# A change to a kernel

A Trainium2 kernel in raw Bass. Each change is traced through the code before it is run; then its result is given, and at the end why.

## The inputs

From the reference program:

~~~python
D_MODEL = 1024
BATCH = 1
SEQ = 512
DEPTH = 1
DEC_BATCH = 8
DEC_SEQ = 4
PAST_LEN = 1024
PAGE_SIZE = 128
GLA_HEADS = 4
GLA_DK = 64
GLA_DV = 128
GLA_GATE_RANK = 16
GLA_TAU = 16.0
GLA_CHUNK = 16
GLA_WIDTH = GLA_HEADS * GLA_DV
NSA_HEADS = 8
NSA_KV_GROUPS = 2
NSA_REP = NSA_HEADS // NSA_KV_GROUPS
NSA_DH = 64
NSA_WIDTH = NSA_HEADS * NSA_DH
KV_WIDTH = NSA_KV_GROUPS * NSA_DH
CMP_STRIDE = 16
CMP_LEN = 2 * CMP_STRIDE
SEL_BLOCK = 64
SEL_PER = SEL_BLOCK // CMP_STRIDE
SEL_TOP_N = 16
WINDOW = 512
Q_BLOCK = 64
D_FF = 2816
CONV_W = 3
RMS_EPS = 1e-6
BIG = 1e30
IN_SIZES = (GLA_HEADS * GLA_DK, GLA_HEADS * GLA_DK, GLA_WIDTH, GLA_GATE_RANK, GLA_WIDTH,
            NSA_WIDTH, KV_WIDTH, KV_WIDTH, KV_WIDTH, KV_WIDTH, KV_WIDTH, KV_WIDTH, 3 * NSA_HEADS)
D_IN = sum(IN_SIZES)
kernel_name = "hymba_gla_nsa_convffn_step"
~~~

The reference program's inputs, by name, type and shape:

~~~text
x_prompt: float32 [1, 512, 1024]
x_sample: float32 [8, 4, 1024]
cache_kv: float32 [1, 80, 128, 4, 2, 64]
cache_win: float32 [1, 8, 512, 2, 2, 64]
state_gla: float32 [1, 8, 4, 64, 128]
state_conv: float32 [1, 8, 2, 2816]
page_table: int32 [8, 8]
c_prompt: float32 [1, 1024]
c_sample: float32 [8, 1024]
norm1: float32 [1, 1024]
norm2: float32 [1, 1024]
w_ada: float32 [1, 1024, 6144]
b_ada: float32 [1, 6144]
w_in: float32 [1, 1024, 2856]
w_gla_a: float32 [1, 16, 256]
b_gla_a: float32 [1, 256]
gla_norm: float32 [1, 512]
q_norm: float32 [1, 64]
kc_norm: float32 [1, 64]
ks_norm: float32 [1, 64]
kw_norm: float32 [1, 64]
w_ck: float32 [1, 32, 64, 64]
w_cv: float32 [1, 32, 64, 64]
nsa_norm: float32 [1, 512]
w_out: float32 [1, 1024, 1024]
w_up: float32 [1, 1024, 2816]
w_gate: float32 [1, 1024, 2816]
conv_w: float32 [1, 3, 2816]
conv_b: float32 [1, 2816]
w_down: float32 [1, 2816, 1024]
~~~

## The kernel

This version passes the check below. Parts that the changes do not touch are left out, as marked.

~~~python
from contextlib import ExitStack
import numpy as np
import concourse.bass as bass
from concourse import mybir
F32 = mybir.dt.float32
I32 = mybir.dt.int32
F32R = mybir.dt.float32r
ALU = mybir.AluOpType
ACT = mybir.ActivationFunctionType
AX = mybir.AxisListType
P = 128
D = 1024
KD = D // P
SEQ = 512
NB = 8
TS = 4
NS = NB * TS
PAIRS = NB // 2
PR = 2 * 8 * TS
TOK = SEQ + NS
HALF = TOK // 2
QT = SEQ // P
TILES = QT + 1
ROWS = [P] * QT + [NS]
PAST = 1024
PAGES = PAST // P
H = 4
DK = 64
# ... lines 29 to 31 left out
G = 2
R = 4
DH = 64
# ... lines 35 to 38 left out
NSEL = PAST // 64
WIN = 512
DF = 2816
FT = DF // P
EPS = 1e-6
BIG = 1e30
SEQS = 1 + NB
TAU = 16.0
# ... lines 47 to 52 stand in the diff
             ("w", C_KC + 512, C_END - C_KC - 512), ("a", 9), ("a", 10), ("a", 11)])
SLOT = KD * 528
PLACE = [0, 1, 2, 3, 0, 1, 0, 1, 0, 0, 0, 1, 0, 0, 1, 0, 1, 0]
# ... lines 56 to 71 left out
def constant_columns():
    at, cols = 0, {}
# ... lines 74 to 80 stand in the diff
CC, CW = constant_columns()
def constants():
    c = np.zeros((P, CW), np.float32)
    def put(name, a):
        a = np.asarray(a, np.float32)
        c[:a.shape[0], CC[name][0]:CC[name][0] + a.shape[1]] = a
    slope = 2.0 ** -np.arange(1, G * R + 1)
# ... lines 88 to 105 left out
    rs, rt = slope[row // TS][:, None], (row % TS)[:, None]
# ... lines 107 to 113 left out
    put("dcbias", rs * (PAST + rt - (CST * np.arange(NCS)[None] + CMP - 1)))
    g = np.arange(PR) // (R * TS)
    put("group", (g[:, None] == g[None]) & (row[:, None] % TS == row[None] % TS))
# ... lines 117 to 122 stand in the diff
    def __init__(self, eng, sem):
        self.eng, self.sem, self.base, self.n, self.i, self.per = eng, sem, 0, 0, None, 0
    def mark(self, ins):
        ins.then_inc(self.sem, 1)
        self.n += 1
    def settle(self):
        at = self.base + self.n
        self.eng.wait_ge(self.sem, at if self.i is None else self.i * self.per + at)
    def link(self, ins):
        self.mark(ins)
        self.settle()
    def enter(self, i, per):
        self.base, self.n, self.i, self.per = self.base + self.n, 0, i, per
    def leave(self, turns):
        assert self.n == self.per, (self.n, self.per)
        self.base, self.n, self.i = self.base + turns * self.per, 0, None
def hybrid_layer(nc, A, out, cst):
    scr_gate = nc.dram_tensor("scr_gate", (2, G * R, TS, 3, PAIRS), F32, kind="Internal").ap()
    scr_o = nc.dram_tensor("scr_o", (NB, G, R, TS, DH), F32, kind="Internal").ap()
    with ExitStack() as ctx:
        def sb(name, shape, dt=F32):
            return ctx.enter_context(nc.sbuf_tensor(name, shape, dt))
        def sem(name):
            return ctx.enter_context(nc.semaphore(name))
        ctx.enter_context(nc.allow_non_contiguous_dma(reason="small gathers of gates and scalars"))
        twin = [ctx.enter_context(nc.psum_tensor(f"bank{n}", [P, 2, 512], F32)) for n in ("01", "23", "47", "56")]
        bank = [twin[n][:, h, :] for n, h in ((0, 0), (0, 1), (1, 0), (1, 1), (2, 0), (3, 0), (3, 1), (2, 1))]
# ... lines 150 to 159 left out
        with ExitStack() as scope:
            feat, ring, z, gr, qk, room = [scope.enter_context(nc.sbuf_tensor(n, sh, F32)) for n, sh in shapes.items()]
        same_place = {n: sb(n + "_r", sh, F32R) for n, sh in shapes.items()}
        qT, kT = qk[:, 0:R, :], qk[:, R:R + 4, :]
        def rounded(ap):
            return bass.AP(tensor=same_place[ap.tensor.name], offset=ap.offset, ap=ap.ap)
        def high_part(ap):
            return rounded(ap).bitcast(F32)
# ... lines 168 to 170 left out
        cols = sb("cols", [P, 74])
# ... lines 172 to 174 left out
        gates = sb("gates", [P, TILES, 24])
        qgain = sb("qgain", [P, 1])
        nss = sb("nss", [P, TILES])
        gss = sb("gss", [P, TILES, H + 1])
        table = sb("table", [1, NB * PAGES], I32)
        x = room[:, 14000:14000 + TILES * D].rearrange("p (t d) -> p t d", d=D)
        def at(a, *shape, rows=P):
            n = 1
            for s in shape:
                n *= s
            v = room[0:rows, a:a + n]
            if len(shape) == 2:
                return v.rearrange("p (a b) -> p a b", b=shape[1])
            if len(shape) == 3:
                return v.rearrange("p (a b c) -> p a b c", b=shape[1], c=shape[2])
            return v
        def const(name, rows=P):
            return cs[0:rows, CC[name][0]:CC[name][1]]
        def spread(ap, n):
            return ap.unsqueeze(len(ap.shape)).to_broadcast(list(ap.shape) + [n])
        def among(ap, n):
            return ap.unsqueeze(1).to_broadcast([ap.shape[0], n] + list(ap.shape[1:]))
# ... lines 197 to 221 left out
        S = at(0, 2, DV)
        att, kdT, kdsT, utmp = at(256, 2, 2, P), at(768, 2, P), at(1024, 2, P, rows=NS), at(1280, DV)
        s0 = at(16560, NB, 2, DV)
# ... lines 225 to 240 stand in the diff
        dsel, dwin = at(7168, PAST + NS, rows=PR), at(8224, WIN + NS, rows=PR)
        dpt = at(8768, 15, PR)
# ... lines 243 to 272 left out
        rstd_ok, xn_ok, xn_t, feat_ok = map(sem, ("rstd_ok", "xn_ok", "xn_t", "feat_ok"))
# ... lines 274 to 278 left out
        la_out, la_ok, lal_ok, lag_ok, b_out, dl_ok, ex_ok, glaq_ok = map(
            sem, ("la_out", "la_ok", "lal_ok", "lag_ok", "b_out", "dl_ok", "ex_ok", "glaq_ok"))
        dec_ok, keyc_ok, att_out, att_ok, o_out, o_ok = map(
            sem, ("dec_ok", "keyc_ok", "att_out", "att_ok", "o_out", "o_ok"))
        ld_s0, vm_ok, sg_out, sg_ok = map(sem, ("ld_s0", "vm_ok", "sg_out", "sg_ok"))
        gla_over, ld_wk, ld_wv = map(sem, ("gla_over", "ld_wk", "ld_wv"))
        bd_zero = [sem("bd_zero_k"), sem("bd_zero_v")]
# ... lines 286 to 295 stand in the diff
        st_o, ld_o = map(sem, ("st_o", "ld_o"))
        mx_act, mx_dve, mx_t, mx_ok = map(sem, ("mx_act", "mx_dve", "mx_t", "mx_ok"))
        gs_ok, init_ok = sem("gs_ok"), sem("init_ok")
        ld_w, ld_u = [[sem(f"ld_{n}{k}") for k in range(2)] for n in "wu"]
        ld_d = [[sem(f"ld_d{k}{h}") for h in range(2)] for k in range(2)]
        w_high_ok, w_split, u_high_ok, u_split, d_high_ok, d_split = map(
            sem, ("w_high_ok", "w_split", "u_high_ok", "u_split", "d_high_ok", "d_split"))
        fh_ok, fl_ok, ah_ok, al_ok = map(sem, ("fh_ok", "fl_ok", "ah_ok", "al_ok"))
        y_ok, res_ok, a_ok = [[sem(f"{n}_ok{k}") for k in range(2)] for n in ("y", "res", "a")]
        y_out, yt_out = map(sem, ("y_out", "yt_out"))
        u_out, cv_ok, cvd_ok, gel_ok = map(sem, ("u_out", "cv_ok", "cvd_ok", "gel_ok"))
# ... lines 307 to 313 stand in the diff
            mine = [u for u in UNITS if u[1] == n]
            done_a, done_u = done_a + (item[0] == "a"), done_u + len(mine)
# ... lines 316 to 328 left out
        def unit_home(unit):
# ... lines 330 to 332 left out
            return {"gqk": gqk[:, j, 0:SEQ], "ga": gaT[:, 0:SEQ], "gr": gr[:, j, 0:SEQ]}[name]
        def piece_home(s, w):
            if w == 6:
# ... lines 336 to 342 stand in the diff
            eng.wait_ge(s, n + (2 if s in PRIMED_TWICE else 1))
        block = ctx.enter_context(nc.Block())
        @block.sync
        def _(sp):
            for s in PRIMED:
                sp.sem_inc(s, 1)
# ... lines 349 to 415 left out
            def load_values(i):
                for s in range(2):
# ... lines 418 to 424 stand in the diff
                        sp.dma_start(vpage[:, s, n * P:(n + 1) * P],
                                     cache[bass.ds(page, 1), :, 384:512].rearrange("a p c -> (a p) c")).then_inc(ld_v, 16)
# ... lines 427 to 439 left out
            with sp.Fori(0, KD // 2) as i:
                for s in range(2):
# ... lines 442 to 444 left out
                    sp.dma_start(slot[:, 0:H, :], w_out[0:H * DV, col].rearrange(
                        "(k p) n -> p k n", p=P)).then_inc(ld_w[s], 16)
                    for g in range(G):
# ... lines 448 to 454 stand in the diff
                for s in range(2):
                    primed(sp, u_split, i * 2 + (s - 1))
                    for j in range(2):
                        sp.dma_start(u_raw[s][:, j * KD * P:(j + 1) * KD * P].rearrange("p (k n) -> p k n", k=KD),
                                     w_ug[j][:, :, bass.ds(i * 2 * P + s * P, P)]).then_inc(ld_u[s], 16)
# ... lines 460 to 493 left out
        def _(pool):
# ... lines 495 to 500 left out
                pool.tensor_scalar(vm[0][:, b, :], z[0:NS, QT, 0:H * DV], const("seqmask", NS)[:, b:b + 1], None,
                                   ALU.mult).then_inc(vm_ok, 1)
# ... lines 503 to 508 left out
            pool.dma_start(out[6].rearrange("l b (p hh) d e -> (l b hh d) p e", p=2), S).then_inc(st_gla, 16)
            pool.wait_ge(gla_over, 1)
            pool.dma_start(out[7].rearrange("l b (p hh) d e -> (l hh d) b p e", p=2), s0).then_inc(st_gla, 16)
# ... lines 512 to 517 stand in the diff
                               gates[b * TS:(b + 1) * TS, QT, :].rearrange("t (j h) -> t j h", j=3)).then_inc(st_gate, 16)
            pool.wait_ge(kv_ok, 1)
            pool.dma_start(kv_p[0, 0].rearrange("(t p) a g d -> p t (a g d)", p=P),
                           z[:, 0:QT, Z_KC:Z_KW]).then_inc(st, 16)
            pool.dma_start(kv_s[0].rearrange("b t a g d -> (b t) (a g d)"), z[0:NS, QT, Z_KC:Z_KW]).then_inc(st, 16)
# ... lines 523 to 557 left out
        def _(pe):
            def flip(dst, src, n=P):
                return pe.transpose(dst, src, ident[0:n, 0:n])
# ... lines 561 to 692 left out
            for h in range(H):
                p, part = h // 2, slice((h % 2) * DK, (h % 2 + 1) * DK)
# ... lines 695 to 703 left out
            for h in range(H):
                p, part = h // 2, slice((h % 2) * DK, (h % 2 + 1) * DK)
# ... lines 706 to 718 left out
            for half in range(2):
# ... lines 720 to 722 left out
                for h in range(H):
                    p, part = h // 2, slice((h % 2) * DK, (h % 2 + 1) * DK)
# ... lines 725 to 776 left out
            for t in range(QT):
# ... lines 778 to 780 left out
                pe.wait_ge(cp_ok, t + 1)
                if t >= 2:
                    pe.wait_ge(cpt_ok, t - 1)
                for g in range(G):
# ... lines 785 to 835 stand in the diff
                    pe.wait_ge(ld_kw, i * 32 + 16 * (s + 1))
                elif w % 3 == 0:
# ... lines 838 to 844 left out
            def sample_turn(i, following):
# ... lines 846 to 853 left out
                for s in range(2):
                    rs, q = slice(s * NS, (s + 1) * NS), qbd[:, s].rearrange("p g r -> p (g r)")
# ... lines 856 to 897 left out
                for s in range(2):
                    rs = slice(s * NS, (s + 1) * NS)
# ... lines 900 to 906 left out
                    pe.matmul(bank[7][rs, P:2 * P], dpt[0:NS, 13, rs], z[0:NS, QT, Z_VW:Z_VW + P], start=False, stop=True)
                    last = pe.matmul(bank[7][rs, 2 * P:3 * P], dpt[0:NCS, 14, rs], dvc[:, s, :], start=True, stop=True)
# ... lines 909 to 926 stand in the diff
            def split_product(dst, high, low, x_high, x_low, first, last):
                pe.matmul(dst, rounded(high), rounded(x_high), start=first, stop=False)
                pe.matmul(dst, rounded(high), rounded(x_low), start=False, stop=False)
                return pe.matmul(dst, rounded(low), rounded(x_high), start=False, stop=last)
            def residual_product(first):
                tiles = FT if first else KD
# ... lines 933 to 981 left out
        def _(act_eng):
            a = act_eng
            steps = Steps(a, act_steps)
            def root(dst, src, scale):
                steps.link(a.activation(dst, src, ACT.Ln, bias=eps[0:src.shape[0]], scale=scale))
                return a.activation(dst, dst, ACT.Exp, scale=-0.5)
# ... lines 988 to 1019 left out
            def decays(step):
# ... lines 1021 to 1023 left out
                for c in range(NCH):
                    n = (c + 1) * CH
                    last = a.activation(decay[u][:, c, 0:n], bT[:, p, t * P:t * P + n], ACT.Exp,
                                        bias=ref[:, p, t, c:c + 1], scale=-1.0)
# ... lines 1028 to 1056 left out
            a.activation(qT[:, :, SEQ:TOK], bank[0][:, 0:R * NS].rearrange("p (r n) -> p r n", r=R), ACT.Copy,
                         scale=qgain[:, 0:1]).then_inc(qT_ok, 1)
            a.activation(silu, gr[:, :, :], ACT.Exp, scale=-1.0).then_inc(mx_act, 1)
            for t in range(TILES):
# ... lines 1061 to 1066 left out
                a.activation(at(1408, 512)[0:m], z[0:m, t, 0:512], ACT.Square).then_inc(mx_act, 1)
            a.wait_ge(gs_ok, TILES)
            root(gss[:, :, 0:H], gss[:, :, 0:H], 1.0 / DV).then_inc(mx_act, 1)
            a.wait_ge(cmp_pe, 4)
            root(krs[:, 0:NCP], bank[6][:, 0:NCP], 1.0 / DH).then_inc(cmp_act, 1)
# ... lines 1072 to 1094 stand in the diff
            def sample_turn(i, following):
                def pieces(lo, hi):
# ... lines 1097 to 1103 left out
                a.activation(pc, pc, ACT.Exp, bias=dsm[:, 0:1], scale=-1.0, accum_out=dsm[:, 1:2]).then_inc(da_act, 1)
                pieces(2, 14)
                primed(a, da_dve, i * 10 + 8)
                a.activation(dsel, dsel, ACT.Exp, bias=dsm[:, 2:3], scale=-1.0, accum_out=dsm[:, 4:5])
# ... lines 1108 to 1113 stand in the diff
                steps.leave(PAIRS - 1)
# ... lines 1115 to 1123 stand in the diff
                    a.dma_start(z[b * TS:(b + 1) * TS, QT, Z_Q:Z_Q + 512].rearrange(
                        "t (r g d) -> t r g d", g=G, d=DH)[:, :, g, :],
                        scr_o[b, g].rearrange("r t d -> t r d")).then_inc(ld_o, 16)
            a.wait_ge(ld_o, 16 * 2 * NB)
# ... lines 1128 to 1140 stand in the diff
                    primed(a, y_out, i * 2 + (s - 1))
                    a.sem_inc(passed, 1)
                    a.activation(rounded(w_high[s]), w_raw[s], ACT.Copy).then_inc(w_high_ok, 1)
            def rounded_up(i, s):
                a.wait_ge(ld_u[s], i * 32 + 32)
                primed(a, u_out, i * 2 + (s - 1))
                a.sem_inc(passed, 1)
                a.activation(rounded(u_high[s]), u_raw[s], ACT.Copy).then_inc(u_high_ok, 1)
            primed(a, res_ok[0], KD)
            primed(a, res_ok[1], KD)
# ... lines 1151 to 1157 stand in the diff
                taps = conv[:, bass.ds(n, 1), :].rearrange("p a c -> p (a c)")
                inp = cin[:, s, :].rearrange("p (b c) -> p b c", c=6)
# ... lines 1160 to 1164 left out
                a.activation(cv[:, s, :], up, ACT.Identity, bias=taps[:, 19:20],
                             scale=taps[:, 18:19]).then_inc(cv_ok, 1)
# ... lines 1167 to 1198 left out
        def _(v):
            steps = Steps(v, dve_steps)
# ... lines 1201 to 1220 left out
            def norm(turn):
                first = 3 * KD * turn
# ... lines 1223 to 1356 left out
            for half in range(2):
                v.wait_ge(sg_out, 4 + half)
                for p in range(2):
                    part = s0[:, 4 * half:4 * half + 4, p, :]
# ... lines 1361 to 1370 left out
            for t in range(TILES):
# ... lines 1372 to 1374 left out
                rs = sq[0:m, t, 0:8].rearrange("p (g r) -> p g r", g=G)
# ... lines 1376 to 1418 left out
            v.wait_ge(mx_act, TILES + 2)
            for t in range(TILES):
# ... lines 1421 to 1438 stand in the diff
                                   op0=ALU.mult, op1=ALU.mult).then_inc(cmp_dve, 1)
            def block_weights(t):
                u = t % 2
                s, mn, rs = csc[u], cmn[:, u, :], crs[:, u, :]
                v.wait_ge(cs_out, t + 1)
                if t >= 2:
                    v.wait_ge(cpt_out, t - 1)
                bias = const("cbias")[:, t * 256:(t + 1) * 256].rearrange("p (h n) -> p h n", n=32)
                for g in range(G):
                    last = v.tensor_tensor(s[:, g * R:(g + 1) * R, :],
                                           bank[u + 2 * g][:, 0:P].rearrange("p (h n) -> p h n", n=32),
                                           bias[:, g * R:(g + 1) * R, :], ALU.add)
                link(last)
                link(v.tensor_reduce(mn, s, AX.X, ALU.min))
# ... lines 1453 to 1510 stand in the diff
                        part = slice(g * DH, (g + 1) * DH)
                        last = v.tensor_copy(qbd[part, s, g].rearrange("p (r t) -> p r t", r=R),
                                             qT[part, :, bass.ds(i * 2 * TS + (SEQ + s * TS), TS)])
                last.then_inc(dq_ok, 1)
            def sample_turn(i, following):
# ... lines 1516 to 1551 left out
                link(v.tensor_tensor(peq, peq, const("block", PR)[:, 1:15], ALU.mult))
                link(v.tensor_reduce(dsm[:, 7:8], peq, AX.X, ALU.max))
                link(v.tensor_scalar(drop, const("block", PR), dsm[:, 7:8], BIG, ALU.is_equal, ALU.mult))
# ... lines 1555 to 1569 left out
                link(v.scalar_tensor_tensor(out=o, in0=bank[7][0:PR, P:2 * P], scalar=dsm[:, 5:6], in1=o,
                                            op0=ALU.mult, op1=ALU.add))
# ... lines 1572 to 1597 stand in the diff
                            ALU.mult).then_inc(mx_ok, 1)
            def residual(first):
                gate = (2 + 3 * first) * KD
                with v.Fori(0, KD // 2) as i:
                    for s in range(2):
# ... lines 1603 to 1615 left out
                        v.tensor_tensor(xp, bank[4 + s][:, :].rearrange("p (t c) -> p t c", t=QT), xp,
                                        ALU.add).then_inc(res_ok[s], 1)
                        xs = x[0:NS, QT, col]
# ... lines 1619 to 1637 stand in the diff
                    n = i * 2 + s
                    up = span[2 * s]
# ... lines 1640 to 1685 left out
~~~

## The check

Each version is built for the chip and then run in the instruction-level simulator with its race detector on. The run must end, and the outputs must be finite and agree with the reference within bounds. A version can fail by a data race, a semaphore race, a deadlock, NaN or inf, wrong values, a read of memory that it has not written, or a refusal by the build. The simulator fills memory that was never written with NaN and refuses most reads of bytes that still belong to an earlier tile.

## Change 1, to the kernel above

~~~diff
--- before.py
+++ after.py
@@ -47,6 +47,7 @@
 C_GQ, C_GV, C_GA, C_GR, C_NQ, C_KC, C_END = 0, 512, 1024, 1040, 1552, 2064, 2856
 Z_GV, Z_Q, Z_KC, Z_VC, Z_KS, Z_VS, Z_KW, Z_VW, Z_NG = 0, 512, 1024, 1152, 1280, 1408, 1536, 1664, 1792
 ZW = Z_NG + 3 * G * R
+PTW = 1664
 STREAM = ([("a", n) for n in range(4)]
           + [("w", 0, 512), ("w", C_GA, 528), ("w", C_GV, 512),
              ("w", C_NQ, 512), ("a", 4), ("a", 5), ("a", 6), ("w", C_KC, 512), ("a", 7), ("a", 8),
@@ -74,7 +75,7 @@
     for name, width in (("ident", P), ("eps", 1), ("dist", SEQ), ("cbias", QT * G * R * 32), ("cmask", QT * 32),
                         ("tri", P), ("tri16", P), ("stri", NS), ("stri16", NS), ("pair", P),
                         ("sbias", PAST), ("nbias", PAIRS * NS), ("wbias", WIN), ("dcbias", NCS + 1),
-                        ("group", PR), ("seqmask", NB), ("block", NSEL), ("slope", G * R)):
+                        ("group", PR), ("seqmask", NB), ("block", NSEL), ("slope", G * R), ("ones", P)):
         cols[name] = (at, at + width)
         at += width
     return cols, at
@@ -117,6 +118,7 @@
     put("seqmask", b[:, None] == np.arange(NB)[None])
     put("block", np.tile(np.arange(NSEL), (P, 1)))
     put("slope", np.tile(slope, (P, 1)))
+    put("ones", np.ones((P, P)))
     put("eps", np.full((P, 1), EPS))
     return c
 class Steps:
@@ -225,16 +227,17 @@
         vm = [at(6048, 4, H * DV, rows=NS), at(9696, 4, H * DV, rows=NS)]
         wga, bga = at(11264, 256, rows=16), at(11520, 256, rows=1)
         wc = [ring[:, kv, 0:CMP * P].rearrange("p (j e) -> p j e", j=CMP) for kv in range(2)]
-        kcn, ksq, krs = at(6656, 32), at(6688, 32), at(6720, 32)
-        vrep, vcr = at(6752, 4, 32), at(8608, G, R * DH)
-        vcr = vcr.rearrange("p g (r d) -> p g r d", r=R)
-        csc = [at(7008 + 256 * n, G * R, 32) for n in range(2)]
-        cpt = [at(7520 + 256 * n, 2, P) for n in range(2)]
-        cmn, crs = at(8032, 2, G * R), at(8048, 2, G * R)
-        qcur, hbias = at(8096, SEQ), at(8608, G, SEQ)
-        sc = [at(9632 + 512 * n, SEQ) for n in range(4)]
-        pt = [at(11680 + 512 * n, SEQ) for n in range(2)]
-        smn, srs, sfac = at(12704, 4), at(12708, 4), at(12712, 4)
+        hb = at(0, 2 * R, SEQ)
+        osq = [hb[:, 2 * r, :] for r in range(R)]
+        pt = [[at(4096 + (2 * n + g) * PTW, PTW) for g in range(G)] for n in range(2)]
+        cpt = at(10752, G, SEQ)
+        kcn, ksq, krs = at(11776, 32), at(11808, 32), at(11840, 32)
+        vrep, vcr = at(11872, 4, 32), at(12000, P)
+        csc = [at(12128 + 256 * n, G * R, 32) for n in range(2)]
+        cmn, crs = at(12640, 2, G * R), at(12656, 2, G * R)
+        smn, srs, sfac = at(12672, 8), at(12680, 8), at(12688, 8)
+        orr = at(13488, SEQ)
+        sc = [z[:, n, Z_Q:Z_Q + SEQ] for n in range(4)] + [feat[:, n, 0:SEQ] for n in range(4)]
         kpage, kwin = at(14000, PAGES, 384), at(17072, 4, P)
         vpage, vwin = at(11416, 2, PAGES * P), at(17584, 2, 4 * P)
         dTc, dTs, dTw = at(0, 2, 2, PAST), at(4096, 2, PAST), at(6144, 2, WIN)
@@ -286,10 +289,12 @@
         st, st_y = sem("st"), sem("st_y")
         st_gla, st_gate = sem("st_gla"), sem("st_gate")
         cmp_pe, cmp_dve, cmp_act = map(sem, ("cmp_pe", "cmp_dve", "cmp_act"))
-        cs_out, cs_ok, ce_ok, cp_ok, cpt_out, cpt_ok, co_out, co_ok = map(
-            sem, ("cs_out", "cs_ok", "ce_ok", "cp_ok", "cpt_out", "cpt_ok", "co_out", "co_ok"))
-        qcur_ok, s_out, s_ok, e_ok, t_out, t_ok, pv_out, pv_ok = map(
-            sem, ("qcur_ok", "s_out", "s_ok", "e_ok", "t_out", "t_ok", "pv_out", "pv_ok"))
+        cs_out, cs_ok, ce_ok, cp_ok, cpt_out, cpt_ok = map(
+            sem, ("cs_out", "cs_ok", "ce_ok", "cp_ok", "cpt_out", "cpt_ok"))
+        hb_free, hb_ok, s_out, s_ok, e_ok, f_ok, t_out, ta_ok, td_ok = map(
+            sem, ("hb_free", "hb_ok", "s_out", "s_ok", "e_ok", "f_ok", "t_out", "ta_ok", "td_ok"))
+        pv_out, op_out, osq_ok, ov_ok, ss_out, orr_ok, mg_t = map(
+            sem, ("pv_out", "op_out", "osq_ok", "ov_ok", "ss_out", "orr_ok", "mg_t"))
         ld_k, ld_kw, v_free, passed = [sem("ld_k0"), sem("ld_k1")], sem("ld_kw"), sem("v_free"), sem("passed")
         ld_v, dt_out, dt_act, dq_ok = map(sem, ("ld_v", "dt_out", "dt_act", "dq_ok"))
         da_pe, da_dve, da_act = map(sem, ("da_pe", "da_dve", "da_act"))
@@ -307,7 +312,15 @@
         ut_t, ut_ok = sem("ut_t"), sem("ut_ok")
         dve_steps, act_steps = sem("dve_steps"), sem("act_steps")
         GD = 16
-        ATT = [(g, br, t) for g in range(G) for br in range(2) for t in range(QT)]
+        ATT = [(r, br, t, g) for r in range(R) for br in range(2) for t in range(QT) for g in range(G)]
+        NU = len(ATT)
+        def copied(u):
+            on_dve = [ATT[n][2] == 0 for n in range(u + 1)]
+            return (td_ok, sum(on_dve)) if on_dve[u] else (ta_ok, u + 1 - sum(on_dve))
+        def pt_home(u):
+            r, br, t, g = ATT[u]
+            first = pt[br][g][:, t * P:(t + 1) * P]
+            return bass.AP(tensor=first.tensor, offset=first.offset, ap=[first.ap[0], [384, t + 1], [1, P]])
         DONE = []
         done_a = done_u = done_s = 0
         for n, item in enumerate(STREAM):
@@ -336,7 +349,7 @@
                 return dTw[:, s, :]
             half = slice((w // 3) * 512, (w // 3 + 1) * 512)
             return dTs[:, s, half] if w % 3 == 2 else dTc[:, w % 3, s, half]
-        PRIMED = [s_ok, t_ok, pv_ok, pv_out, t_out, s_out, dt_out, da_dve, yt_out, v_free,
+        PRIMED = [dt_out, da_dve, yt_out, v_free,
                   *y_ok, *res_ok, *a_ok]
         PRIMED_TWICE = [y_out, u_out, w_split, u_split]
         def primed(eng, s, n):
@@ -418,7 +431,7 @@
                     pages = page_numbers(i, s)
                     if s == 0:
                         if isinstance(i, int):
-                            primed(sp, pv_ok, 64)
+                            sp.wait_ge(pv_out, 2 * R)
                         else:
                             primed(sp, v_free, i)
                     for n, page in enumerate(pages):
@@ -448,7 +461,7 @@
                         sp.dma_start(slot[g * DH:(g + 1) * DH, H:KD, :],
                                      w_out[H * DV + g * R * DH:H * DV + (g + 1) * R * DH, col].rearrange(
                                          "(r d) n -> d r n", d=DH)).then_inc(ld_w[s], 16)
-            sp.wait_ge(mx_t, KD + 1)
+            sp.wait_ge(mx_t, 1)
             sp.wait_ge(st, 16 * 12)
             w_ug = [A[n][0].rearrange("(k p) n -> p k n", p=P) for n in ("w_up", "w_gate")]
             with sp.Fori(0, FT // 2) as i:
@@ -512,6 +525,14 @@
             for kv, n in ((1, -2), (0, -1)):
                 pool.wait_ge(*DONE[n])
                 pool.memset(wc[kv][DH:P, :, 0:DH], 0.0).then_inc(bd_zero[kv], 1)
+            pool.wait_ge(bd_zero[0], 2)
+            pool.wait_ge(bd_zero[1], 2)
+            pool.wait_ge(hb_free, 1)
+            pool.wait_ge(st_gla, 32)
+            for r in range(R):
+                for g in range(G):
+                    pool.tensor_scalar(hb[:, 2 * r + g, :], const("dist"), const("slope")[:, g * R + r:g * R + r + 1], None,
+                                       ALU.mult).then_inc(hb_ok, 1)
             pool.wait_ge(gate_ok, 1)
             for b in range(NB):
                 pool.dma_start(scr_gate[b % 2, :, :, :, b // 2].rearrange("h t j -> t j h"),
@@ -785,51 +806,65 @@
                     last = flip(bank[4 + u][:, g * P:(g + 1) * P],
                                 csc[u][:, g * R:(g + 1) * R, :].rearrange("p a b -> p (a b)"))
                 last.then_inc(cpt_out, 1)
-                pe.wait_ge(cpt_ok, t + 1)
-                if t >= 2:
-                    pe.wait_ge(co_ok, t - 1)
+            pe.wait_ge(cs_ok, QT)
+            pe.wait_ge(cpt_ok, QT)
+            def scores(n):
+                for u in (2 * n, 2 * n + 1):
+                    r, br, t, g = ATT[u]
+                    if u >= 4:
+                        pe.wait_ge(s_ok, u - 3)
+                    pe.matmul(bank[u % 4][:, 0:(t + 1) * P], qT[g * DH:(g + 1) * DH, r, t * P:(t + 1) * P],
+                              kT[g * DH:(g + 1) * DH, 2 + br, 0:(t + 1) * P], start=True, stop=True).then_inc(s_out, 1)
+            def weights(n):
+                for u in (2 * n, 2 * n + 1):
+                    t = ATT[u][2]
+                    pe.wait_ge(f_ok, u + 1)
+                    if u >= 2:
+                        pe.wait_ge(*copied(u - 2))
+                    for k in range(t + 1):
+                        last = flip(bank[4 + u % 2][:, k * P:(k + 1) * P], sc[u % 8][:, k * P:(k + 1) * P])
+                    last.then_inc(t_out, 1)
+            def block_values(r):
+                if r >= 2:
+                    pe.wait_ge(osq_ok, r - 1)
                 for g in range(G):
-                    last = pe.matmul(bank[6 + u][:, g * R * DH:(g + 1) * R * DH], cpt[u][:, g, :], vcr[:, g],
-                                     start=True, stop=True)
-                last.then_inc(co_out, 1)
-            pe.wait_ge(cp_ok, QT)
-            pe.wait_ge(cpt_ok, QT)
-            pe.wait_ge(co_ok, QT)
-            with pe.Fori(0, R) as i:
-                def scores(u):
-                    g, br, t = ATT[u]
-                    primed(pe, s_ok, i * 16 + max(u - 3, 0))
-                    pe.matmul(bank[u % 4][:, 0:(t + 1) * P], qcur[g * DH:(g + 1) * DH, t * P:(t + 1) * P],
-                              kT[g * DH:(g + 1) * DH, 2 + br, 0:(t + 1) * P], start=True, stop=True).then_inc(s_out, 1)
-                def weights(u):
-                    t = ATT[u][2]
-                    pe.wait_ge(e_ok, i * 16 + (u + 1))
-                    primed(pe, t_ok, i * 16 + max(u - 1, 0))
-                    for k in range(t + 1):
-                        last = flip(bank[4 + u % 2][:, k * P:(k + 1) * P], sc[u % 4][:, k * P:(k + 1) * P])
-                    last.then_inc(t_out, 1)
-                def values(u):
-                    g, br, t = ATT[u]
-                    primed(pe, t_ok, i * 16 + (u + 1))
-                    primed(pe, pv_ok, i * 16 + max(u - 1, 0))
-                    v0 = (Z_VS if br == 0 else Z_VW) + g * DH
-                    for k in range(t + 1):
-                        last = pe.matmul(bank[6 + u % 2][:, 0:DH], pt[u % 2][:, k * P:(k + 1) * P],
-                                         z[:, k, v0:v0 + DH], start=(k == 0), stop=(k == t))
-                    last.then_inc(pv_out, 1)
-                pe.wait_ge(qcur_ok, i + 1)
-                scores(0)
-                scores(1)
-                for u in range(16):
-                    if u + 2 < 16:
-                        scores(u + 2)
-                    weights(u)
-                    if u >= 1:
-                        values(u - 1)
-                values(15)
-            primed(pe, s_ok, 64)
-            primed(pe, t_ok, 64)
-            primed(pe, pv_ok, 64)
+                    pe.matmul(bank[6 + r % 2][g * DH:(g + 1) * DH, :], vcr[r * 32:(r + 1) * 32, g * DH:(g + 1) * DH],
+                              cpt[r * 32:(r + 1) * 32, g, :], start=True, stop=False, skip_group_check=True)
+            def values(r, br):
+                u = 16 * r + 8 * br + 7
+                pe.wait_ge(ta_ok, copied(u)[1])
+                pe.wait_ge(*copied(16 * r + 8 * br + 1))
+                v0 = Z_VS if br == 0 else Z_VW
+                for k in range(QT):
+                    for g in range(G):
+                        last = pe.matmul(bank[6 + r % 2][g * DH:(g + 1) * DH, k * P:SEQ],
+                                         z[:, k, v0 + g * DH:v0 + (g + 1) * DH],
+                                         pt[br][g][:, k * 384 + k * P:k * 384 + SEQ],
+                                         start=False, stop=(br == 1 and k == QT - 1), skip_group_check=True)
+                last.then_inc(pv_out, 1)
+            scores(0)
+            scores(1)
+            for n in range(NU // 2):
+                if n + 2 < NU // 2:
+                    scores(n + 2)
+                weights(n)
+                if n % 8 == 0:
+                    block_values(n // 8)
+                if n % 4 == 1 and n >= 4:
+                    values((n // 4 - 1) // 2, (n // 4 - 1) % 2)
+            values(R - 1, 1)
+            pe.wait_ge(osq_ok, R)
+            pe.wait_ge(ta_ok, NU - NU // 4)
+            pe.wait_ge(td_ok, NU // 4)
+            for r in range(R):
+                last = pe.matmul(bank[4][:, :], const("ones"), osq[r], start=(r == 0), stop=(r == R - 1))
+            last.then_inc(ss_out, 1)
+            pe.wait_ge(ov_ok, R)
+            pe.wait_ge(s_ok, NU)
+            for k, n in enumerate((2, 3, 5, 6)):
+                for t in range(QT):
+                    last = flip(bank[n][:, t * P:(t + 1) * P], z[:, t, k * P:(k + 1) * P])
+                last.then_inc(mg_t, 1)
             def piece(i, v):
                 s, w = v // 7, v % 7
                 if w == 6:
@@ -909,18 +944,13 @@
                 last.then_inc(v_free, 1)
             for v in range(14):
                 piece(0, v)
+            pe.wait_ge(orr_ok, 1)
+            pe.wait_ge(mx_ok, H)
             with pe.Fori(0, PAIRS - 1) as i:
                 sample_turn(i, True)
             sample_turn(PAIRS - 1, False)
             primed(pe, da_dve, 10 * PAIRS)
             pe.wait_ge(mx_dve, 1)
-            for k in range(KD):
-                if k >= 7:
-                    pe.wait_ge(mx_ok, k - 6)
-                for t in range(QT):
-                    last = flip(bank[k % 7][:, t * P:(t + 1) * P], z[:, t, k * P:(k + 1) * P])
-                last.then_inc(mx_t, 1)
-            pe.wait_ge(mx_dve, 2)
             for k in range(KD):
                 last = flip(bank[7][:, k * NS:(k + 1) * NS], z[0:NS, QT, k * P:(k + 1) * P], NS)
             last.then_inc(mx_t, 1)
@@ -1072,23 +1102,45 @@
             for t in range(QT):
                 a.wait_ge(cs_ok, t + 1)
                 a.activation(csc[t % 2], csc[t % 2], ACT.Exp).then_inc(ce_ok, 1)
-            a.wait_ge(st_gla, 32)
-            with a.Fori(0, R) as i:
-                def expo(u):
-                    n = (ATT[u][2] + 1) * P
-                    primed(a, s_ok, i * 16 + (u + 1))
-                    primed(a, pv_ok, i * 16 + max(u - 3, 0))
-                    a.activation(sc[u % 4][:, 0:n], sc[u % 4][:, 0:n], ACT.Exp, bias=smn[:, u % 4:u % 4 + 1],
-                                 scale=-1.0, accum_out=srs[:, u % 4:u % 4 + 1]).then_inc(e_ok, 1)
-                expo(0)
-                for u in range(16):
-                    if u + 1 < 16:
-                        expo(u + 1)
-                    n = (ATT[u][2] + 1) * P
-                    primed(a, t_out, i * 16 + (u + 1))
-                    primed(a, pv_out, i * 16 + max(u - 1, 0))
-                    a.activation(pt[u % 2][:, 0:n], bank[4 + u % 2][:, 0:n], ACT.Copy).then_inc(t_ok, 1)
-            primed(a, pv_ok, 64)
+            def expo(n):
+                for u in (2 * n, 2 * n + 1):
+                    w = (ATT[u][2] + 1) * P
+                    a.wait_ge(s_ok, u + 1)
+                    if u >= 8:
+                        a.wait_ge(f_ok, u - 7)
+                    a.activation(sc[u % 8][:, 0:w], sc[u % 8][:, 0:w], ACT.Exp, bias=smn[:, u % 8:u % 8 + 1],
+                                 scale=-1.0, accum_out=srs[:, u % 8:u % 8 + 1]).then_inc(e_ok, 1)
+            def transposed(n):
+                for u in (2 * n, 2 * n + 1):
+                    t = ATT[u][2]
+                    if copied(u)[0] is td_ok:
+                        continue
+                    a.wait_ge(t_out, u + 1)
+                    if u >= 16 and (u % 8) < 4:
+                        a.wait_ge(pv_out, u // 8 - 1)
+                    a.activation(pt_home(u), bank[4 + u % 2][:, 0:(t + 1) * P].rearrange("p (k c) -> p k c", c=P),
+                                 ACT.Copy).then_inc(ta_ok, 1)
+            def out_squares(r):
+                a.wait_ge(ov_ok, r + 1)
+                a.activation(osq[r], bank[6 + r % 2][:, :], ACT.Square).then_inc(osq_ok, 1)
+            expo(0)
+            for n in range(NU // 2):
+                if n + 1 < NU // 2:
+                    expo(n + 1)
+                transposed(n)
+                if n % 8 == 2 and n >= 8:
+                    out_squares(n // 8 - 1)
+            out_squares(R - 1)
+            a.wait_ge(ss_out, 1)
+            root(orr, bank[4][:, :], 1.0 / (G * R * DH)).then_inc(orr_ok, 1)
+            def rounded_features(turn, first, last):
+                ready, n = ((mx_ok, 0), (feat_ok, 10))[turn]
+                for k in range(first, min(last, KD)):
+                    a.wait_ge(ready, n + k + 1)
+                    a.activation(rounded(qk[:, k, 0:SEQ]), feat[:, k, 0:SEQ], ACT.Copy).then_inc(fh_ok, 1)
+                if last > KD:
+                    a.wait_ge(ready, n + KD + 2)
+                    a.activation(rounded(qk[:, :, SEQ:TOK]), feat[:, :, SEQ:TOK], ACT.Copy).then_inc(fh_ok, 1)
             def piece(i, v):
                 primed(a, dt_out, i * 14 + (v + 8))
                 a.activation(piece_home(v // 7, v % 7), bank[v % 2][:, :], ACT.Copy).then_inc(dt_act, 1)
@@ -1108,6 +1160,7 @@
                 a.activation(dwin, dwin, ACT.Exp, bias=dsm[:, 3:4], scale=-1.0, accum_out=dsm[:, 5:6]).then_inc(da_act, 1)
             for v in range(14):
                 piece(0, v)
+            rounded_features(0, 0, KD)
             with a.Fori(0, PAIRS - 1) as i:
                 steps.enter(i, 1)
                 sample_turn(i, True)
@@ -1115,9 +1168,6 @@
             sample_turn(PAIRS - 1, False)
             primed(a, v_free, PAIRS)
             primed(a, da_dve, 10 * PAIRS)
-            for t in range(QT):
-                steps.link(a.activation(at(4608, 512), z[:, t, 512:1024], ACT.Square, accum_out=gss[:, t, H:H + 1]))
-            root(gss[:, 0:QT, H], gss[:, 0:QT, H], 1.0 / (G * R * DH)).then_inc(mx_act, 1)
             a.wait_ge(st_o, GD + 16 * 2 * NB)
             for b in range(NB):
                 for g in range(G):
@@ -1128,13 +1178,7 @@
             steps.link(a.activation(at(4608, 512)[0:NS], z[0:NS, QT, 512:1024], ACT.Square,
                                     accum_out=gss[0:NS, QT, H:H + 1]))
             root(gss[0:NS, QT, H:H + 1], gss[0:NS, QT, H:H + 1], 1.0 / (G * R * DH)).then_inc(mx_act, 1)
-            def rounded_features(turn, ready, n):
-                for k in range(KD):
-                    a.wait_ge(ready, n + k + 1)
-                    a.activation(rounded(qk[:, k, 0:SEQ]), feat[:, k, 0:SEQ], ACT.Copy).then_inc(fh_ok, 1)
-                a.wait_ge(ready, n + KD + 2)
-                a.activation(rounded(qk[:, :, SEQ:TOK]), feat[:, :, SEQ:TOK], ACT.Copy).then_inc(fh_ok, 1)
-            rounded_features(0, mx_ok, 0)
+            rounded_features(0, KD, KD + 1)
             with a.Fori(0, KD // 2) as i:
                 for s in range(2):
                     a.wait_ge(ld_w[s], i * 48 + 48)
@@ -1151,7 +1195,7 @@
             norm_roots(1)
             primed(a, y_out, KD)
             rounded_up(0, 0)
-            rounded_features(1, feat_ok, 10)
+            rounded_features(1, 0, KD + 1)
             def convolution(i, s):
                 n = i * 2 + s
                 up = span[2 * s]
@@ -1421,18 +1465,15 @@
                 m = ROWS[t]
                 og = z[0:m, t, 0:512].rearrange("p (h d) -> p h d", d=DV)
                 last = v.tensor_tensor(og, og, spread(gss[0:m, t, 0:H], DV), ALU.mult)
+            last.then_inc(hb_free, 1)
             v.wait_ge(cmp_pe, 1)
             v.memset(vrep[:, :, NCP:32], 0.0)
             v.tensor_copy(vrep[:, :, 0:NCP], among(bank[5][:, 0:NCP], 4)).then_inc(cmp_dve, 1)
             v.wait_ge(cmp_pe, 2)
             link(v.tensor_copy(kcn[:, 0:NCP], bank[4][:, 0:NCP]))
             v.tensor_tensor(ksq[:, 0:NCP], kcn[:, 0:NCP], kcn[:, 0:NCP], ALU.mult).then_inc(cmp_dve, 1)
-            link(v.memset(vcr, 0.0))
             v.wait_ge(cmp_pe, 3)
-            for r in range(R):
-                part = slice(r * 32, (r + 1) * 32)
-                last = v.tensor_copy(vcr[part, :, r, :], bank[7][part, 0:P].rearrange("p (g d) -> p g d", g=G))
-            last.then_inc(cmp_dve, 1)
+            v.tensor_copy(vcr, bank[7][:, 0:P]).then_inc(cmp_dve, 1)
             v.memset(kcn[:, NCP:32], 0.0)
             v.wait_ge(cmp_act, 1)
             v.scalar_tensor_tensor(out=kcn[:, 0:NCP], in0=kcn[:, 0:NCP], scalar=cols[:, 64:65], in1=krs[:, 0:NCP],
@@ -1453,58 +1494,68 @@
                 v.tensor_tensor(s, spread(mn, 32), s, ALU.subtract).then_inc(cs_ok, 1)
                 v.wait_ge(ce_ok, t + 1)
                 link(v.tensor_reduce(rs, s, AX.X, ALU.add))
-                v.tensor_tensor(s, s, among(const("cmask")[:, t * 32:(t + 1) * 32], G * R), ALU.mult).then_inc(cp_ok, 1)
+                steps.mark(v.tensor_tensor(s, s, among(const("cmask")[:, t * 32:(t + 1) * 32], G * R), ALU.mult))
                 link(v.reciprocal(rs, rs))
                 link(v.tensor_tensor(rs, rs, gates[:, t, 0:G * R], ALU.mult))
+                v.tensor_tensor(s, s, spread(rs, 32), ALU.mult).then_inc(cp_ok, 1)
             block_weights(0)
             for t in range(QT):
-                u = t % 2
-                v.wait_ge(cpt_out, t + 1)
-                v.tensor_copy(cpt[u], bank[4 + u][:, 0:2 * P].rearrange("p (g n) -> p g n", g=2)).then_inc(cpt_ok, 1)
                 if t + 1 < QT:
                     block_weights(t + 1)
-                v.wait_ge(co_out, t + 1)
-                v.tensor_tensor(z[:, t, Z_Q:Z_KC].rearrange("p (r g d) -> p g r d", g=G, r=R),
-                                bank[6 + u][:, :].rearrange("p (g r d) -> p g r d", g=G, r=R),
-                                spread(crs[:, u, :].rearrange("p (g r) -> p g r", g=G), DH), ALU.mult).then_inc(co_ok, 1)
-            v.wait_ge(st_gla, 32)
-            with v.Fori(0, R) as i:
-                steps.enter(i, 16 * 2)
-                primed(v, s_out, i * 16)
-                primed(v, s_ok, i * 16)
-                v.tensor_copy(qcur, qT[:, bass.ds(i, 1), 0:SEQ].rearrange("p a n -> p (a n)"))
-                for g in range(G):
-                    last = v.tensor_scalar(hbias[:, g, :], const("dist"),
-                                           const("slope")[:, bass.ds(i + g * R, 1)], None, ALU.mult)
-                last.then_inc(qcur_ok, 1)
-                v.wait_ge(qcur_ok, i + 1)
-                def biased(u):
-                    g, br, t = ATT[u]
-                    n = (t + 1) * P
-                    primed(v, s_out, i * 16 + (u + 1))
-                    primed(v, t_out, i * 16 + max(u - 3, 0))
-                    v.sem_inc(passed, 1)
-                    v.tensor_tensor_reduce(sc[u % 4][:, 0:n], bank[u % 4][:, 0:n], hbias[:, g, SEQ - n:SEQ], 1.0, 3e38,
-                                           ALU.add, ALU.min, smn[:, u % 4:u % 4 + 1]).then_inc(s_ok, 1)
-                biased(0)
-                biased(1)
-                for u in range(16):
-                    if u + 2 < 16:
-                        biased(u + 2)
-                    g, br, t = ATT[u]
-                    w = u % 4
-                    v.wait_ge(e_ok, i * 16 + (u + 1))
-                    link(v.reciprocal(sfac[:, w:w + 1], srs[:, w:w + 1]))
-                    link(v.tensor_tensor(sfac[:, w:w + 1], sfac[:, w:w + 1],
-                                         gates[:, t, bass.ds(i + ((1 + br) * G * R + g * R), 1)], ALU.mult))
-                    primed(v, pv_out, i * 16 + (u + 1))
-                    o = z[:, t, bass.ds(i * P + (Z_Q + g * DH), DH)]
-                    v.scalar_tensor_tensor(out=o, in0=bank[6 + u % 2][:, 0:DH], scalar=sfac[:, w:w + 1], in1=o,
-                                           op0=ALU.mult, op1=ALU.add).then_inc(pv_ok, 1)
-                steps.leave(R)
+                v.wait_ge(cpt_out, t + 1)
+                v.tensor_copy(cpt[:, :, t * P:(t + 1) * P],
+                              bank[4 + t % 2][:, 0:2 * P].rearrange("p (g n) -> p g n", g=2)).then_inc(cpt_ok, 1)
+            def biased(n):
+                for u in (2 * n, 2 * n + 1):
+                    r, br, t, g = ATT[u]
+                    w = (t + 1) * P
+                    v.wait_ge(s_out, u + 1)
+                    v.wait_ge(hb_ok, 2 * r + g + 1)
+                    if u >= 8:
+                        v.wait_ge(t_out, u - 7)
+                    v.tensor_tensor_reduce(sc[u % 8][:, 0:w], bank[u % 4][:, 0:w], hb[:, 2 * r + g, SEQ - w:SEQ], 1.0, 3e38,
+                                           ALU.add, ALU.min, smn[:, u % 8:u % 8 + 1]).then_inc(s_ok, 1)
+            def gated(n):
+                r, br, t, _ = ATT[2 * n]
+                f = (2 * n) % 8
+                v.wait_ge(e_ok, 2 * n + 2)
+                link(v.reciprocal(sfac[:, f:f + 2], srs[:, f:f + 2]))
+                for u in (2 * n, 2 * n + 1):
+                    g = ATT[u][3]
+                    w, head = (t + 1) * P, (1 + br) * G * R + g * R + r
+                    v.tensor_scalar(sc[u % 8][:, 0:w], sc[u % 8][:, 0:w], sfac[:, u % 8:u % 8 + 1],
+                                    gates[:, t, head:head + 1], ALU.mult, ALU.mult).then_inc(f_ok, 1)
+            def transposed(n):
+                for u in (2 * n, 2 * n + 1):
+                    t = ATT[u][2]
+                    if copied(u)[0] is ta_ok:
+                        continue
+                    v.wait_ge(t_out, u + 1)
+                    if u >= 16:
+                        v.wait_ge(pv_out, u // 8 - 1)
+                    v.tensor_copy(pt_home(u), bank[4 + u % 2][:, 0:(t + 1) * P].rearrange("p (k c) -> p k c", c=P)).then_inc(td_ok, 1)
+            def out_columns(r):
+                v.wait_ge(pv_out, 2 * r + 2)
+                v.tensor_scalar(feat[:, H + r, 0:SEQ], bank[6 + r % 2][:, :], cols[:, 70 + r:71 + r], None,
+                                ALU.mult).then_inc(ov_ok, 1)
+            biased(0)
+            for n in range(NU // 2):
+                if n + 1 < NU // 2:
+                    biased(n + 1)
+                gated(n)
+                transposed(n)
+                if n % 8 == 2 and n >= 8:
+                    out_columns(n // 8 - 1)
+            out_columns(R - 1)
+            for k, n in enumerate((2, 3, 5, 6)):
+                v.wait_ge(mg_t, k + 1)
+                v.tensor_tensor(feat[:, k, 0:SEQ], bank[n][:, :], gr[:, k, 0:SEQ], ALU.mult).then_inc(mx_ok, 1)
+            v.wait_ge(orr_ok, 1)
+            v.wait_ge(ov_ok, R)
+            for r in range(R):
+                v.tensor_tensor(feat[:, H + r, 0:SEQ], feat[:, H + r, 0:SEQ], orr, ALU.mult).then_inc(mx_ok, 1)
             link(v.memset(qbd, 0.0))
             v.wait_ge(st_o, GD)
-            primed(v, pv_ok, 64)
             def queries(i):
                 for s in range(2):
                     for g in range(G):
@@ -1572,26 +1623,26 @@
                 v.scalar_tensor_tensor(out=o, in0=bank[7][0:PR, 2 * P:3 * P],
                                        scalar=mine[:, 0:1].rearrange("p a b -> p (a b)"), in1=o,
                                        op0=ALU.mult, op1=ALU.add).then_inc(da_dve, 1)
+            def feature_rest(turn, first, tiles):
+                for k in range(first, min(tiles, KD)):
+                    v.wait_ge(fh_ok, 9 * turn + k + 1)
+                    v.tensor_tensor(rounded(feat[:, k, 0:SEQ]), feat[:, k, 0:SEQ], high_part(qk[:, k, 0:SEQ]),
+                                    ALU.subtract).then_inc(fl_ok, 1)
+            def sample_rest(turn):
+                v.wait_ge(fh_ok, 9 * turn + 9)
+                v.tensor_tensor(rounded(feat[:, :, SEQ:TOK]), feat[:, :, SEQ:TOK], high_part(qk[:, :, SEQ:TOK]),
+                                ALU.subtract).then_inc(fl_ok, 1)
             queries(0)
+            feature_rest(0, 0, KD)
             with v.Fori(0, PAIRS - 1) as i:
                 steps.enter(i, 18)
                 sample_turn(i, True)
                 steps.leave(PAIRS - 1)
             sample_turn(PAIRS - 1, False)
             v.wait_ge(mx_act, TILES + 3)
-            for t in range(QT):
-                last = v.tensor_scalar(z[:, t, 512:1024], z[:, t, 512:1024], gss[:, t, H:H + 1], None, ALU.mult)
-            last.then_inc(mx_dve, 1)
-            for k in range(KD):
-                v.wait_ge(mx_t, k + 1)
-                if k < H:
-                    v.tensor_tensor(feat[:, k, 0:SEQ], bank[k % 7][:, :], gr[:, k, 0:SEQ], ALU.mult).then_inc(mx_ok, 1)
-                else:
-                    v.tensor_scalar(feat[:, k, 0:SEQ], bank[k % 7][:, :], cols[:, 66 + k:67 + k], None, ALU.mult).then_inc(mx_ok, 1)
-            v.wait_ge(mx_act, TILES + 4)
             v.tensor_scalar(z[0:NS, QT, 512:1024], z[0:NS, QT, 512:1024], gss[0:NS, QT, H:H + 1], None,
                             ALU.mult).then_inc(mx_dve, 1)
-            v.wait_ge(mx_t, KD + 1)
+            v.wait_ge(mx_t, 1)
             tail = bank[7][:, 0:KD * NS].rearrange("p (k n) -> p k n", k=KD)
             v.tensor_tensor(feat[:, 0:H, SEQ:TOK], tail[:, 0:H, :], gr[:, :, SEQ:TOK], ALU.mult).then_inc(mx_ok, 1)
             v.tensor_tensor(feat[:, H:KD, SEQ:TOK], tail[:, H:KD, :], spread(cols[:, 66 + H:66 + KD], NS),
@@ -1619,19 +1670,12 @@
                         v.tensor_tensor(xs, bank[6 + s][0:NS, 0:P], xs, ALU.add).then_inc(res_ok[s], 1)
             v.wait_ge(ld_x, 64)
             v.wait_ge(st, 16 * 12)
-            def feature_rest(turn, tiles):
-                for k in range(tiles):
-                    v.wait_ge(fh_ok, 9 * turn + k + 1)
-                    v.tensor_tensor(rounded(feat[:, k, 0:SEQ]), feat[:, k, 0:SEQ], high_part(qk[:, k, 0:SEQ]),
-                                    ALU.subtract).then_inc(fl_ok, 1)
-                v.wait_ge(fh_ok, 9 * turn + 9)
-                v.tensor_tensor(rounded(feat[:, :, SEQ:TOK]), feat[:, :, SEQ:TOK], high_part(qk[:, :, SEQ:TOK]),
-                                ALU.subtract).then_inc(fl_ok, 1)
-            feature_rest(0, KD)
+            sample_rest(0)
             residual(0)
             norm_rows(1)
             norm(1)
-            feature_rest(1, 5)
+            feature_rest(1, 0, 5)
+            sample_rest(1)
             with v.Fori(0, FT // 2) as i:
                 steps.enter(i, 2 * 2)
                 for s in range(2):
~~~

### Trace

1. Hunks, in order.
   - Constants: `PTW = 1664`, and a `ones` block of 128 columns.
   - Layout of `room`: `hb` 0..4096, `osq` inside it, four `pt` at 4096..10752, `cpt` 10752..11776, small tiles to 12696, `orr` 13488..14000. `sc` moves to `z` and `feat`.
   - Semaphores: `co_*`, `qcur_ok`, `pv_ok` and `t_ok` go. `hb_*`, `f_ok`, `ta_ok`, `td_ok`, `op_out`, `osq_ok`, `ov_ok`, `ss_out`, `orr_ok` and `mg_t` come. `PRIMED` shrinks.
   - `ATT` becomes 64 static units, with `copied` and `pt_home`.
   - SP: `pv_out` 8 and `mx_t` 1. Pool: builds `hb`.
   - PE, ACT, DVE: attention unrolled, block values accumulated in PSUM banks 6/7, norm by a ones matmul, prompt merge moved before decoding.
   - `rounded_features` and `feature_rest` are split into prompt and sample parts.

2. Does `pt_home` lay blocks where `values` reads? Block (k,t) starts at t*128 + k*384. Row k therefore spans k*512 .. k*384+512: 0..512, 512..896, 1024..1280, 1536..1664. These are disjoint and end exactly at `PTW`. `values` reads `k * 384 + k * P:k * 384 + SEQ` into output columns `k * P:SEQ`, so widths 512, 384, 256, 128 agree. Every t>=k block is written. Four tiles end at 4096+6656=10752, where `cpt` begins.

3. PSUM accumulation. `block_values(r)` writes all 512 columns of bank 6+r%2 with `start=True`, g=0 on partitions 0..63 and g=1 on 64..127. The Trainium skill's PSUM page clears bits per bank and written quadrant, so the second start does not clear the first. Both use the same row tile. `values` then accumulates with `start=False` on set bits. Calls by n: 5→(0,0), 9→(0,1), 13→(1,0), 17→(1,1), 21, 25, 29→(3,0), then `values(R - 1, 1)`. That gives eight `pv_out`, matching `2 * R`. Block starts fall at n=0,8,16,24, each before its own values. For r=2, `osq_ok` 1 means both readers of bank 6 finished, because ACT squares only after `ov_ok` 1.

4. Operands of the block product: `vcr` row r*32+n comes from `vrep` copied four times. `cpt` rows are (r,n), since the transpose flattens four heads by 32. K=32 at starts 0, 32, 64, 96 is a legal row position. Gating now needs `s` times `rs`. The masked product is marked, and the following `link` settles past it before `spread(rs, 32)` is used. `cp_ok` sits on the final multiply, and PE waits on `cp_ok` before the flips.

5. Compression loop: could calling `block_weights(t+1)` before the copy of t lock? PE needs `cpt_ok` t-1 only from t=2. DVE reaches `block_weights(2)` after copy 0, and needs `cpt_out` 1, already given. `block_weights(3)` follows copy 1 and needs `cpt_out` 2. Nothing waits in a circle.

6. Pipeline, first trips. PE issues `scores(0)`, `scores(1)`, then at n=0 `scores(2)` needs `s_ok` 1 and 2, given by `biased(0)`. `weights(0)` needs `f_ok` 1, 2. DVE runs `biased(1)` (scores 2, 3 present), then `gated(0)` on `e_ok` 2. Closed.
   Middle, n=8: DVE `biased(9)`, u=18, waits `t_out` 11, supplied by `weights(5)`. `transposed(8)` for u=16 waits `t_out` 17 and `pv_out` 1, supplied at PE n=5. PE n=9 calls `values(0, 1)`: u=15, ACT count 12, DVE count 4, all from copies through trip 7. At n=10 DVE waits `pv_out` 2, then ACT waits `ov_ok` 1. PE's `weights(10)` needs only `expo(10)` and copies of trip 9, already issued.
   Last: `values(3,1)`, `out_columns(3)` and `out_squares(3)` chain forward.

7. Slot reuse. `sc[u%8]` is rewritten after `t_out` u-7, unit u-8's flips. `smn` is covered by the same chain (exp, `f_ok`, flip). `srs` is rewritten after `f_ok` u-7, which follows the linked reciprocal. Score bank u%4 waits `s_ok` u-3. Banks 4/5 wait `copied(u - 2)`. `pt[br][g]` waits `pv_out` u//8-1: u=24 needs 2, the (0,1) product. ACT tests at u%8 2 and 3, its first unit of each tile, and later ones follow on the same engine.

8. `osq[r]` overlays `hb[:, 2r]`. Is the bias still being read? ACT writes after `ov_ok` r+1, issued on DVE after all units of head r, and ACT has itself waited `s_ok` for each. `hb` over `S` and the square scratch at 1408: `hb_free` follows `mx_act` TILES+2, and Pool waits `st_gla` 32. Removing that wait on ACT and DVE exposes no printed write of `S` or `s0` by them. Which other room bytes the compression reads below 4096 is left out.

9. Pool waits `bd_zero` 2 on each semaphore; the printed line adds one. The block below the diagonal is zeroed there; the opposite block must be zeroed somewhere in left-out lines, and whether it increments is not visible. A count of two is consistent with two off-diagonal blocks.

10. Vpage lands at 11416..13464, over `cpt`, `csc`, `srs`, `sfac`. Its wait, `pv_out` 8, follows all flips, hence all `f_ok`, and PE's block products. `orr` starts above 13464. Key pieces written by ACT over `osq` and `pt` come after `ss_out`, which follows every such PE read.

11. Norm and merge. Ones times squares sums partitions, and accumulation over r gives 512 terms, matching `1.0 / (G * R * DH)`. Bank 4 is free after `ta_ok` 48 and `td_ok` 16. `cols` 70+r equals old 66+k for k=4+r. Merge banks 2, 3, 5, 6 wait `s_ok` 64, the copies, `osq_ok` and `ov_ok`. The flips read `z` columns 0..512, outside `sc`. `feat[:, 0..3]` is overwritten after `mg_t`, later than the last flip. The `orr` multiply waits `ov_ok` 4 and `orr_ok`.

12. Counts: `mx_ok` 4+4+2=10, and the sample part waits 10. `fh_ok` is 8+1 per turn. `mx_act` reaches 7, then 8=TILES+3. `mx_dve` 1 and `mx_t` 1 have one producer each. `act_steps` and `dve_steps` are tracked outside the loops, so the later `enter` bases follow. Rounding prompt columns of `qk` early touches 0..512, while the sample queries read from 512 up. PE's sample turn waits `orr_ok` and `mx_ok` 4, so banks 2 to 6 have been read.

13. Operand legality: Pool touches SBUF only. Two fp32 pointer scalars share a dtype. `tensor_tensor_reduce` has one PSUM input. The sum of SBUF cannot be formed; growth is 512 bytes per partition.

14. No printed fault is found. The riskiest access is Pool's early write of `hb` over old scratch, closed as far as printed by `pool.wait_ge(hb_free, 1)` and `pool.wait_ge(st_gla, 32)`. Residual doubt sits on unseen scratch there and the `bd_zero` total. The forecast is a pass.

Verdict before the run: it passes the check (chance of passing: 76 in 100).

### Result

The version passed the check. It also gave the right result on a Trainium2 chip.

## Why change 1 passed

A near version failed with a data race:

~~~text
PsumBankConflict: PSUM bank conflict (core 0): Activation READ(bank56) and the earlier DVE READ(bank56) both use PSUM bank 7, partitions 0-31, and nothing orders them: the earlier instruction is DVE instruction #356 and engine Activation is only synchronized with DVE instructions through #355.
[cut]
~~~

From that version to this one:

~~~diff
--- before.py
+++ after.py
@@ -828,5 +828,4 @@
                 if r >= 2:
                     pe.wait_ge(osq_ok, r - 1)
-                    pe.wait_ge(ov_ok, r - 1)
                 for g in range(G):
                     pe.matmul(bank[6 + r % 2][g * DH:(g + 1) * DH, :], vcr[r * 32:(r + 1) * 32, g * DH:(g + 1) * DH],
@@ -1123,5 +1122,5 @@
                                  ACT.Copy).then_inc(ta_ok, 1)
             def out_squares(r):
-                a.wait_ge(pv_out, 2 * r + 2)
+                a.wait_ge(ov_ok, r + 1)
                 a.activation(osq[r], bank[6 + r % 2][:, :], ACT.Square).then_inc(osq_ok, 1)
             expo(0)
~~~

The closest call is the output bank of a finished head, `bank[6 + r % 2]`. Two engines read it: DVE in `out_columns` (the `tensor_scalar` into `feat[:, H + r, 0:SEQ]`) and ACT in `out_squares` (the `Square` into `osq[r]`). The PSUM page of the Trainium skill states the rule: two engines on one bank and 32-partition quadrant at once collide, reads against reads included.

Here `a.wait_ge(ov_ok, r + 1)` orders the pair. `ov_ok` is incremented by the DVE read itself, so ACT starts after that read has completed. PE's next use of the bank waits `osq_ok` at `r - 1`, and `osq_ok` comes after `ov_ok`, so one wait covers both readers.

The near version let ACT wait `pv_out` at `2 * r + 2`, the same value DVE waits for. Both readers were released by one PE product. Its message names exactly this: an Activation READ and a DVE READ of bank 7 in partitions 0-31, with ACT synchronized only through DVE instruction #355 and the read being #356. Its extra PE wait on `ov_ok` protected the rewrite of the bank and did nothing between the two reads.

The trace in hindsight. The forecast was right. Step 3 decided it: "ACT squares only after `ov_ok` 1" is the order the near version lacked. The step uses it for bank reuse by PE and does not name the read-read conflict; step 14 picks Pool's write of `hb` as the riskiest access instead. Step 8 says "ACT has itself waited `s_ok` for each", and a recount bears it out: when `out_squares(0)` is issued in trip n=10, ACT has waited `s_ok` for the units of trips 0 to 11, which cover head 0. Step 6 is inexact in "needs only `expo(10)` and copies of trip 9": `weights(10)` waits `f_ok` 21 and 22, which `gated(10)` gives on DVE. DVE issues `gated(10)` before `out_columns(0)`, so the conclusion of the step stands. Steps 8 and 9 rest on left-out lines, the early scratch and the second `bd_zero` increment; the pass shows that the counts are met and that no race was seen there.

To carry over. When two engines each read one PSUM bank after the same producer, check that one waits for a semaphore the other's read increments; a shared wait on the producer leaves a bank collision even though nothing is written.
